# A change to a kernel

A Trainium2 kernel in Tile. Each change is traced through the code before it is run; then its result is given, and at the end why.

## The inputs

From the reference program:

~~~python
D_MODEL = 1024
BATCH = 1
SEQ = 128
DEPTH = 2
DEC_BATCH = 1
DEC_SEQ = 512
PAST_LEN = 128
GRID_W = 64
N_EVEN = (DEPTH + 1) // 2
N_ODD = DEPTH // 2
N_MOD = 9
EPS = 1e-6
D_FF = 2816
ROPE_BASE = 10000.0
RET_HEADS = 4
RET_DK = 64
RET_DV = 128
RET_CHUNK = 128
SGU_GROUPS = 4
SGU_CH = 128
SGU_CHUNK = 128
DIFF_HEADS = 8
DIFF_DH = 64
Q_BLOCK = 128
EVEN_IN = 2 * RET_HEADS * RET_DK + 2 * RET_HEADS * RET_DV + 2 * SGU_GROUPS * SGU_CH
EVEN_MIX = RET_HEADS * RET_DV + SGU_GROUPS * SGU_CH
ODD_IN = 3 * DIFF_HEADS * 2 * DIFF_DH
ODD_MIX = DIFF_HEADS * 2 * DIFF_DH
kernel_name = "hybrid_diffusion_retention_sgu_diffattn_step"
_drawn_inputs = setup_inputs
def setup_inputs(seed: int = 0) -> dict:
    key = jax.random.key(seed)
    ks = jax.random.split(key, 24)
    def nrm(k, shape, s):
        return jax.random.normal(k, shape, jnp.float32) * s
    p = 1.0 - 2.0 ** (-5.0 - jnp.arange(RET_HEADS, dtype=jnp.float32))
    base_logit = jnp.log(p) - jnp.log1p(-p)
    return {
        'x_prompt': nrm(ks[0], (BATCH, SEQ, D_MODEL), 1.0),
        'x_sample': nrm(ks[1], (DEC_BATCH, DEC_SEQ, D_MODEL), 1.0),
        'state_ret_fwd': nrm(ks[2], (DEC_BATCH, N_EVEN, RET_HEADS, RET_DK, RET_DV), 0.5),
        'state_ret_bwd': nrm(ks[3], (DEC_BATCH, N_EVEN, RET_HEADS, RET_DK, RET_DV), 0.5),
        'cache_k': nrm(ks[4], (DEC_BATCH, N_ODD, PAST_LEN, DIFF_HEADS, 2 * DIFF_DH), 1.0),
        'cache_v': nrm(ks[5], (DEC_BATCH, N_ODD, PAST_LEN, DIFF_HEADS, 2 * DIFF_DH), 1.0),
        'c': nrm(ks[6], (DEC_BATCH, D_MODEL), 1.0),
        'c_ctx': nrm(ks[7], (D_MODEL,), 1.0),
        'ada_w': nrm(ks[8], (DEPTH, D_MODEL, N_MOD * D_MODEL), 0.5 * D_MODEL ** -0.5),
        'ada_b': nrm(ks[9], (DEPTH, N_MOD * D_MODEL), 0.02),
        'norm_g': 1.0 + nrm(ks[10], (DEPTH, 3, D_MODEL), 0.02),
        'ffn_w_in': nrm(ks[11], (DEPTH, 2, D_MODEL, 2 * D_FF), D_MODEL ** -0.5),
        'ffn_w_out': nrm(ks[12], (DEPTH, 2, D_FF, D_MODEL), D_FF ** -0.5),
        'even_w_in': nrm(ks[13], (N_EVEN, D_MODEL, EVEN_IN), D_MODEL ** -0.5),
        'even_w_out': nrm(ks[14], (N_EVEN, EVEN_MIX, D_MODEL), EVEN_MIX ** -0.5),
        'ret_decay_fwd': base_logit + nrm(ks[15], (N_EVEN, RET_HEADS), 0.1),
        'ret_decay_bwd': base_logit + nrm(ks[16], (N_EVEN, RET_HEADS), 0.1),
        'sgu_w': nrm(ks[17], (N_EVEN, SGU_GROUPS, SGU_CHUNK, SGU_CHUNK), SGU_CHUNK ** -0.5),
        'sgu_b': 1.0 + nrm(ks[18], (N_EVEN, SGU_GROUPS, SGU_CHUNK), 0.1),
        'odd_w_in': nrm(ks[19], (N_ODD, D_MODEL, ODD_IN), D_MODEL ** -0.5),
        'odd_w_out': nrm(ks[20], (N_ODD, ODD_MIX, D_MODEL), ODD_MIX ** -0.5),
        'diff_lambda': nrm(ks[21], (N_ODD, 4, DIFF_DH), 0.1),
        'diff_subln': 1.0 + nrm(ks[22], (N_ODD, 2 * DIFF_DH), 0.02),
        'final_norm': 1.0 + nrm(ks[23], (D_MODEL,), 0.02),
    }
def setup_inputs(seed=0):
    import zlib
    import numpy as np
    out = dict(_drawn_inputs(seed))
    spreads = {}
    factors = {'state_ret_fwd': 40.871,
     'state_ret_bwd': 44.795,
     'sgu_b': 4.042,
     'diff_subln': 31.442,
     'final_norm': 8.299}
    for name, (base, spread) in spreads.items():
        noise = np.random.default_rng([zlib.crc32(name.encode()), seed]).standard_normal(out[name].shape)
        drawn = base * np.exp(spread * noise) if base else spread * noise
        out[name] = __import__('jax').numpy.asarray(drawn.astype(out[name].dtype))
    for name, factor in factors.items():
        out[name] = (out[name] * factor).astype(out[name].dtype)
    return out
~~~

## The kernel

This version passes the check below. Parts that the changes do not touch are left out, as marked.

~~~python
import math
from contextlib import ExitStack
import numpy as np
import concourse.bass as bass
import concourse.tile as tile
from concourse import mybir
from concourse._compat import with_exitstack
F32 = mybir.dt.float32
F32R = mybir.dt.float32r
I32 = mybir.dt.int32
AF = mybir.ActivationFunctionType
ALU = mybir.AluOpType
AX = mybir.AxisListType
PSUM = bass.MemoryType.PSUM
P = 128
D = 1024
KD = D // P
TL = 512
TP = 128
T = TL + TP
DFF = 2816
KF = DFF // P
NMOD = 9
EPS = 1e-6
CHUNKS = (6, 8, 8)
HALVES = ((0, 256), (256, 640))
SEGS = (((0, 256, 0),), ((256, 512, 0), (512, 640, 1)))
NS, NT = 38, 8
MANUAL = False
OORD = (0, 1, 8, 2, 9, 3, 4, 10, 5, 6, 11, 7)
LAMBDA_INIT = 0.8 - 0.6 * math.exp(-0.3)
C_ID, C_ONE, C_COS, C_SIN = 0, 128, 256, 768
C_N = 1280
PHASES = ((0, 0), (0, 1), (0, 2), (1, 0), (1, 1), (1, 2))
R_DPOS, R_DNEG, R_MGE, R_MLE, R_QF, R_QB, R_KF, R_KB = 0, 128, 256, 384, 512, 640, 768, 769
R_N = 770
@with_exitstack
def trunk_kernel(
    ctx: ExitStack,
    tc: tile.TileContext,
    xT: bass.AP,
    condT: bass.AP,
# ... lines 43 to 60 left out
    subln: bass.AP,
    consts: bass.AP,
    rconsts: bass.AP,
    yT: bass.AP,
    o_rf: bass.AP,
    o_rb: bass.AP,
    o_ck: bass.AP,
    o_cv: bass.AP,
):
    nc = tc.nc
    V, S, PE = nc.vector, nc.scalar, nc.tensor
    cp = ctx.enter_context(tc.tile_pool(name="cp", bufs=1))
    wp = ctx.enter_context(tc.tile_pool(name="wp", bufs=1))
    ap_ = ctx.enter_context(tc.tile_pool(name="ap", bufs=1))
    tp = ctx.enter_context(tc.tile_pool(name="tp", bufs=1))
    pp = ctx.enter_context(tc.tile_pool(name="pp", bufs=1, space=PSUM))
    if MANUAL:
        ctx.enter_context(tc.manual_schedule())
    def sbig(name, dt=F32):
        return ap_.tile([P, T], dt, tag="s", bufs=NS, name=name)
    def stmp(name, dt=F32):
        return tp.tile([P, T], dt, tag="t", bufs=NT, name=name)
    def tiny(shape, name, dt=F32):
        return tp.tile(shape, dt, tag="y", bufs=40, name=name)
    def sml(shape, name, dt=F32):
        return tp.tile(shape, dt, tag="c", bufs=4, name=name)
    def psm(name):
        return pp.tile([P, 512], F32, tag="b", bufs=8, name=name)
    bgs = []
    def tick():
        for e in list(bgs):
            e[1] -= 1
            if e[1] < 0:
                step(e)
    def step(e):
        try:
            w = next(e[0])
            e[1] = w or 0
        except StopIteration:
            if e in bgs:
                bgs.remove(e)
    def spawn(gen, wait=0):
        e = [gen, wait]
        bgs.append(e)
        return e
    def finish(e):
        while e in bgs:
            step(e)
    def finish_all():
        while bgs:
            finish(bgs[0])
    cond_sb = cp.tile([P, KD, 2], F32, name="cond_sb")
    nc.scalar.dma_start(out=cond_sb, in_=condT)
    x = [cp.tile([P, T], F32, name=f"x{k}") for k in range(KD)]
    for k in range(KD):
        nc.scalar.dma_start(out=x[k], in_=xT[:, k, :])
    adab = cp.tile([P, 2, NMOD * KD], F32, name="adab")
    nc.gpsimd.dma_start(out=adab, in_=ada_b)
    ng = cp.tile([P, 7, KD], F32, name="ng")
    nc.gpsimd.dma_start(out=ng[:, 0:6, :], in_=norm_g)
    nc.gpsimd.dma_start(out=ng[:, 6, :], in_=fnorm)
    cst = cp.tile([P, C_N], F32, name="cst")
# ... lines 123 to 125 left out
    cosT = cst[:, C_COS:C_COS + TL]
    sinT = cst[:, C_SIN:C_SIN + TL]
    sc = cp.tile([P, KD, 32], F32, name="sc")
    V.memset(sc, 0.0)
    S.activation(out=sc[:, :, 0:2], in_=cond_sb, func=AF.Silu)
    mod = cp.tile([P, 2, NMOD * KD, 2], F32, name="mod")
    coefA = cp.tile([P, 6, KD, 2], F32, name="coefA")
# ... lines 133 to 147 left out
    def ada_groups(l, mods):
        return [("ada", l, m * 4 + j) for m in mods for j in range(4)]
    def ffn_order(l, s):
        r, b = [], 0
        for ci, n in enumerate(CHUNKS):
            r += [("fin", l, s, g) for g in range(b, b + n)]
            r += [("fout", l, s, ci, g) for g in range(4)]
            b += n
        return r
    def weave(ws, ads, start):
        r = list(ws[:start])
        for w in ws[start:]:
            if ads:
                r.append(ads.pop(0))
            r.append(w)
        return r + ads
# ... lines 164 to 171 left out
    raw, pcs = {}, {}
    nord = len(order)
    def emit_load():
        j = st["ld"]
        st["ld"] += 1
        k = order[j]
        t = wp.tile([P, KD * 256], F32, tag="raw", bufs=2, name=f"raw{j}")
        if k[0] == "ada":
            nc.sync.dma_start(out=t, in_=ada_w[k[1], k[2]])
        else:
            a, n = wtab[k]
            nc.sync.dma_start(out=t[:, :n * 256], in_=a[:, :n * 256])
        raw[j] = t
    def load_to(j):
        while st["ld"] <= min(j, nord - 1):
            emit_load()
    def split_piece():
        while st["sp"] < nord and order[st["sp"]][0] == "ada":
            st["sp"] += 1
        j = st["sp"]
        if j >= nord:
            return False
        load_to(j)
        h = st["pc"]
        n = wtab[order[j]][1] // 2
        hi = wp.tile([P, 4, 256], F32R, tag="whi", bufs=5, name=f"whi{j}_{h}")
        lo = wp.tile([P, 4, 256], F32R, tag="wlo", bufs=5, name=f"wlo{j}_{h}")
        hf = hi.rearrange("p k m -> p (k m)")[:, :n * 256]
        lf = lo.rearrange("p k m -> p (k m)")[:, :n * 256]
        t = raw[j][:, h * n * 256:(h + 1) * n * 256]
        S.activation(out=hf, in_=t, func=AF.Copy)
        V.tensor_tensor(out=lf, in0=t, in1=hf.bitcast(F32), op=ALU.subtract)
        pcs[j, h] = (hi, lo, n)
        if h == 1:
            del raw[j]
            st["sp"] += 1
            st["pc"] = 0
        else:
            st["pc"] = 1
        return True
    class Wt:
        def __init__(self, j):
            self.j = j
        def get(self, k):
            n = wtab[order[self.j]][1] // 2
            h = k // n
            while (self.j, h) not in pcs:
                split_piece()
            hi, lo, _ = pcs[self.j, h]
            return hi[:, k - h * n, :], lo[:, k - h * n, :]
    def splits(nxt):
        for h in range(2):
            yield 3
            if (nxt, h) not in pcs and nxt < nord:
                while (nxt, h) not in pcs:
                    split_piece()
    adae = [None]
    def next_group(key):
        while order[st["i"]][0] == "ada":
            if adae[0] is not None:
                finish(adae[0])
            adae[0] = spawn(ada(order[st["i"]]))
            step(adae[0])
        j = st["i"]
        assert order[j] == key, (order[j], key)
        st["i"] += 1
        load_to(j + 2)
        nx = j + 1
        while nx < nord and order[nx][0] == "ada":
            nx += 1
        spawn(splits(nx), 1)
        return Wt(j)
    def ada(key):
        j = st["i"]
        st["i"] += 1
        load_to(j + 1)
        t = raw.pop(j).rearrange("p (k m) -> p k m", k=KD)
        l, g = key[1], key[2]
        ps = psm(f"adaps{l}_{g}")
        for k in range(KD):
            j = k % 4
            PE.matmul(ps[32 * j:32 * j + 32, 0:256], sc[:, k, :], t[:, k, :],
                      start=(k < 4), stop=(k >= 4))
        c = sml([P, 256], f"adac{l}_{g}")
        V.tensor_copy(out=c, in_=ps[:, 0:256])
        yield 3
        for m in range(2):
            PE.transpose(ps[:, 256 + m * P:256 + (m + 1) * P], c[:, m * P:(m + 1) * P], ident)
        yield 1
        r = tiny([P, 2, 2], f"adar{l}_{g}")
        V.tensor_reduce(out=r, in_=ps[:, 256:512].rearrange("p (m j c) -> p m c j", m=2, j=4)[:, :, 0:2, :],
                        axis=AX.X, op=ALU.add)
        mv = mod[:, l, 2 * g:2 * g + 2, :]
        V.tensor_tensor(out=mv, in0=r, in1=adab[:, l, 2 * g:2 * g + 2].unsqueeze(2).broadcast_to([P, 2, 2]), op=ALU.add)
        md, off = (2 * g) // KD, (2 * g) % KD
        if md in (1, 4, 7):
            n = l * 3 + md // 3
            V.scalar_tensor_tensor(
                out=coefA[:, n, off:off + 2, :], in0=mv, scalar=1.0,
                in1=ng[:, n, off:off + 2].unsqueeze(2).broadcast_to([P, 2, 2]), op0=ALU.add, op1=ALU.mult)
        if md in (2, 8):
            V.tensor_scalar(out=mv, in0=mv, scalar1=0.5, scalar2=None, op0=ALU.mult)
    def rsqrt(out, m, n, name):
        h = tiny([P, n], name + "h")
        V.tensor_scalar(out=h, in0=m, scalar1=-0.5, scalar2=None, op0=ALU.mult)
        y = tiny([P, n], name + "y", I32)
        V.tensor_scalar(out=y, in0=m.bitcast(I32), scalar1=-0.5, scalar2=float(0x5F3759DF), op0=ALU.mult, op1=ALU.add)
        y = y.bitcast(F32)
        for it in range(3):
# ... lines 281 to 294 left out
            yield 1
    def split(src, name):
        hi, lo = sbig(name + "h", F32R), sbig(name + "l", F32R)
        S.activation(out=hi, in_=src, func=AF.Copy)
        V.tensor_tensor(out=lo, in0=src, in1=hi.bitcast(F32), op=ALU.subtract)
        return hi, lo
    nacc = {}
    def norm_acc(i, hf, k):
        t0, t1 = HALVES[hf]
        n = t1 - t0
        if (i, hf) not in nacc:
            acc = stmp(f"nq{i}{hf}")
            nacc[i, hf] = acc
            S.activation(out=acc[:, :n], in_=x[k][:, t0:t1], func=AF.Square)
        else:
            acc = nacc[i, hf]
            q = stmp(f"nq{i}{hf}{k}")
            S.activation(out=q[:, :n], in_=x[k][:, t0:t1], func=AF.Square)
            V.tensor_tensor(out=acc[:, :n], in0=acc[:, :n], in1=q[:, :n], op=ALU.add)
# ... lines 314 to 319 left out
        ps = psm(name + "p")
# ... lines 321 to 323 left out
        V.tensor_scalar(out=m, in0=ps[:, 0:nb], scalar1=1.0 / D, scalar2=EPS, op0=ALU.mult, op1=ALU.add)
# ... lines 325 to 333 left out
    def new_h(name):
        return [(sbig(f"{name}h{k}", F32R), sbig(f"{name}l{k}", F32R)) for k in range(KD)]
# ... lines 336 to 342 left out
        hi, lo = hs[i][k]
# ... lines 344 to 353 left out
    def norm_chain(i, hf, wait):
        prod[i, hf] = 0
        yield wait
        yield from norm_rstd(i, hf)
        if i == len(PHASES):
            t0, t1 = HALVES[hf]
            for k in range(KD):
                t = stmp(f"fy{hf}{k}")
                V.scalar_tensor_tensor(out=t[:, :t1 - t0], in0=x[k][:, t0:t1], scalar=ng[:, 6, k:k + 1],
                                       in1=bcs[i, hf][:, :t1 - t0], op0=ALU.mult, op1=ALU.mult)
                nc.sync.dma_start(out=yT[:, k, t0:t1], in_=t[:, :t1 - t0])
                yield 0
            return
        if i not in hs:
            hs[i] = new_h(f"H{i}")
        for k in range(KD):
            norm_apply(i, hf, k)
            prod[i, hf] = k + 1
            yield (1 if hf == 0 else 2)
    chains = {}
    def need_h(i, hf, k):
        while prod[i, hf] <= k:
            step(chains[i, hf])
    def mm3(o, W, mcol, k, act, hf, start, stop):
        t0, t1 = HALVES[hf]
        o = o[:, 0:t1 - t0]
        ahi, alo = act
        wh, wl = W.get(k)
        wh = wh[:, mcol * P:(mcol + 1) * P]
        wl = wl[:, mcol * P:(mcol + 1) * P]
        PE.matmul(o, wh, ahi[:, t0:t1], start=start, stop=False)
        PE.matmul(o, wh, alo[:, t0:t1], start=False, stop=False)
        PE.matmul(o, wl, ahi[:, t0:t1], start=False, stop=stop)
        tick()
    def mm_fm(o, W, mcol, acts, hf, ks=None):
        ks = list(range(len(acts))) if ks is None else ks
        for i, k in enumerate(ks):
            mm3(o, W, mcol, k, acts[k], hf, i == 0, i == len(ks) - 1)
    def first_pair(i, keys, names):
        Ws = [next_group(keys[0])]
        h = hs[i]
        ps = {}
        for hf in range(2):
            if hf == 0:
                for a in range(2):
                    for j in range(2):
                        ps[a, j, 0] = psm(f"{names[a]}{j}0")
                for k in range(KD):
                    need_h(i, 0, k)
                    for a in range(2):
                        if a == 1 and k == 0:
                            Ws.append(next_group(keys[1]))
                        for j in range(2):
                            mm3(ps[a, j, 0], Ws[a], j, k, h[k], 0, k == 0, k == KD - 1)
                yield ps, 0
            else:
                for a in range(2):
                    for j in range(2):
                        ps[a, j, 1] = psm(f"{names[a]}{j}1")
                    for k in range(KD):
                        need_h(i, 1, k)
                        for j in range(2):
                            mm3(ps[a, j, 1], Ws[a], j, k, h[k], 1, k == 0, k == KD - 1)
                    yield ps, 1 + a
    def mm_tm(out, W, acts, tb):
        for k in range(KD):
            ahi, alo = acts[k]
            wh, wl = W.get(k)
            a0, a1 = ahi[:, tb * P:(tb + 1) * P], alo[:, tb * P:(tb + 1) * P]
            PE.matmul(out, a0, wh, start=(k == 0), stop=False)
            PE.matmul(out, a1, wh, start=False, stop=False)
            PE.matmul(out, a0, wl, start=False, stop=(k == KD - 1))
            tick()
    def x_update(ps, m, l, gmod, hf):
        t0 = HALVES[hf][0]
        for a, b, c in SEGS[hf]:
            V.scalar_tensor_tensor(out=x[m][:, a:b], in0=ps[:, a - t0:b - t0],
                                   scalar=mod[:, l, gmod * KD + m, c:c + 1], in1=x[m][:, a:b],
                                   op0=ALU.mult, op1=ALU.add)
    def out_proj(keys, acts, l, gmod, nxt, ks=None):
        for gi, key in enumerate(keys):
            W = next_group(key)
            nm = "op" + "_".join(str(v) for v in key[1:])
            last = nxt is not None and gi == 3
            seq = [(j, hf) for hf in range(2) for j in range(2)] if last else [(j, hf) for j in range(2) for hf in range(2)]
            for j, hf in seq:
                ps = psm(f"{nm}_{j}{hf}")
                mm_fm(ps, W, j, acts, hf, ks)
                x_update(ps, 2 * gi + j, l, gmod, hf)
                if nxt is not None:
                    norm_acc(nxt, hf, 2 * gi + j)
                if last and j == 1:
                    chains[nxt, hf] = spawn(norm_chain(nxt, hf, 3 if hf == 0 else 6))
    def ffn(i, l, s, nxt):
        base = 0
        for ci, n in enumerate(CHUNKS):
            acts = []
            def start_g(g):
                nm = f"a{l}{s}{g}"
                return [sbig(nm + "h", F32R), sbig(nm + "l", F32R), stmp(nm + "s")]
            def fin_half(e, pg, pu, hf):
                ahi, alo, sg = e
                t0, t1 = HALVES[hf]
                S.activation(out=sg[:, t0:t1], in_=pg[:, :t1 - t0], func=AF.Silu)
                V.tensor_tensor(out=sg[:, t0:t1], in0=sg[:, t0:t1], in1=pu[:, :t1 - t0], op=ALU.mult)
                if hf == 1:
                    S.activation(out=ahi, in_=sg, func=AF.Copy)
                    V.tensor_tensor(out=alo, in0=sg, in1=ahi.bitcast(F32), op=ALU.subtract)
            g0 = base
            if base == 0:
                es = [start_g(0), start_g(1)]
                for ps, stg in first_pair(i, [("fin", l, s, 0), ("fin", l, s, 1)], [f"pf{l}{s}{a}" for a in range(2)]):
                    for a in ((0, 1) if stg == 0 else (stg - 1,)):
                        fin_half(es[a], ps[a, 0, min(stg, 1)], ps[a, 1, min(stg, 1)], min(stg, 1))
                acts += [e[:2] for e in es]
                g0 = 2
            for g in range(g0, base + n):
                W = next_group(("fin", l, s, g))
                e = start_g(g)
                ahi, alo, sg = e
                h = hs[i]
                for j in range(2):
                    ps = [psm(f"p{'gu'[j]}{l}{s}{g}{hf}") for hf in range(2)]
                    for hf in range(2):
                        mm_fm(ps[hf], W, j, h, hf)
                        t0, t1 = HALVES[hf]
                        if j == 0:
                            S.activation(out=sg[:, t0:t1], in_=ps[hf][:, :t1 - t0], func=AF.Silu)
                        else:
                            V.tensor_tensor(out=sg[:, t0:t1], in0=sg[:, t0:t1], in1=ps[hf][:, :t1 - t0], op=ALU.mult)
                S.activation(out=ahi, in_=sg, func=AF.Copy)
                V.tensor_tensor(out=alo, in0=sg, in1=ahi.bitcast(F32), op=ALU.subtract)
                acts.append(e[:2])
            lastf = nxt if ci == len(CHUNKS) - 1 else None
            out_proj([("fout", l, s, ci, g) for g in range(4)], acts, l, 2 if s == 0 else 8, lastf)
            base += n
    def rope(dst, src, name):
        sw = stmp(name + "w")
        V.stream_shuffle(out=sw[:, :TL], in_=src[:, :TL], mask=[(i + 16) % 32 for i in range(32)])
        V.tensor_tensor(out=sw[:, :TL], in0=sw[:, :TL], in1=sinT, op=ALU.mult)
        V.tensor_tensor(out=dst[:, :TL], in0=src[:, :TL], in1=cosT, op=ALU.mult)
        V.tensor_tensor(out=dst[:, :TL], in0=dst[:, :TL], in1=sw[:, :TL], op=ALU.add)
    def evac(dst, ps, hf, func=AF.Copy, scale=1.0):
        t0, t1 = HALVES[hf]
        S.activation(out=dst[:, t0:t1], in_=ps[:, :t1 - t0], func=func, scale=scale)
    def proj_fm(key, h, name, dsts, func=(AF.Copy, AF.Copy), scale=(1.0, 1.0), after=None):
        W = next_group(key)
        for j in range(2):
            for hf in range(2):
                ps = psm(f"{name}{j}{hf}")
                mm_fm(ps, W, j, h, hf)
                evac(dsts[j], ps, hf, func[j], scale[j])
            if after is not None:
                after(j)
    def proj_tm(key, h, name, func, after=None):
        W = next_group(key)
        r = [sbig(f"{name}{j}") for j in range(2)]
        for tb0 in (0, 2, 4):
            ps = psm(f"{name}p{tb0}")
            nb = min(2, 5 - tb0)
            for i in range(nb):
                mm_tm(ps[:, i * 256:(i + 1) * 256], W, h, tb0 + i)
            for j in range(2):
                S.activation(out=r[j][:, tb0 * P:(tb0 + nb) * P].rearrange("p (b c) -> p b c", c=P),
                             in_=ps[:, :nb * 256].rearrange("p (b j c) -> p b j c", j=2, c=P)[:, :, j, :], func=func)
        return r
    def transpose5(src, name):
        pa, pb = psm(name + "a"), psm(name + "b")
        for n in range(5):
            PE.transpose((pa if n < 4 else pb)[:, (n % 4) * P:(n % 4 + 1) * P], src[:, n * P:(n + 1) * P], ident)
        return ((pa[:, 0:512], 0, 512, 4), (pb[:, 0:P], 512, 640, 1))
    def rms_blocks(t, name, rows=None):
        sq = stmp(name + "q")
        S.activation(out=sq, in_=t, func=AF.Square)
        m = tiny([P, 5], name + "m")
        V.tensor_reduce(out=m, in_=sq.rearrange("p (n c) -> p n c", n=5), axis=AX.X, op=ALU.add)
        V.tensor_scalar(out=m, in0=m, scalar1=1.0 / P, scalar2=EPS, op0=ALU.mult, op1=ALU.add)
        r = tiny([P, 5], name + "r")
        yield 1
        yield from rsqrt(r, m, 5, name)
        for n in range(5):
            c = slice(n * P, (n + 1) * P)
            if rows is None:
                V.tensor_scalar(out=t[:, c], in0=t[:, c], scalar1=r[:, n:n + 1], scalar2=None, op0=ALU.mult)
            else:
                V.scalar_tensor_tensor(out=t[:, c], in0=t[:, c], scalar=r[:, n:n + 1], in1=rows, op0=ALU.mult, op1=ALU.mult)
    def even_tables():
        rc = [sbig("rc0"), sbig("rc1")]
        nc.gpsimd.dma_start(out=rc[0], in_=rconsts[:, 0:640])
        nc.gpsimd.dma_start(out=rc[1][:, 0:R_N - 640], in_=rconsts[:, 640:R_N])
        dq = tiny([P, 12], "dq")
        nc.gpsimd.dma_start(out=dq, in_=dec)
        z = tiny([P, 12], "dz")
        nd = tiny([P, 12], "dn")
        V.tensor_scalar(out=nd, in0=dq, scalar1=-1.0, scalar2=None, op0=ALU.mult)
        V.tensor_tensor(out=nd, in0=nd, in1=dq, op=ALU.min)
        S.activation(out=z, in_=nd, func=AF.Exp)
        s2 = tiny([P, 12], "ds2")
        V.tensor_scalar(out=s2, in0=z, scalar1=2.0, scalar2=None, op0=ALU.add)
        V.reciprocal(out=s2, in_=s2)
        s1 = cp.tile([P, 12], F32, name="ds1")
        V.tensor_tensor(out=s1, in0=z, in1=s2, op=ALU.mult)
        V.tensor_tensor(out=s2, in0=s1, in1=s1, op=ALU.mult)
        acc = tiny([P, 12], "dacc")
        V.tensor_scalar(out=acc, in0=s2, scalar1=1.0 / 19, scalar2=1.0 / 17, op0=ALU.mult, op1=ALU.add)
        for c in (15, 13, 11, 9, 7, 5, 3, 1):
            V.tensor_tensor(out=acc, in0=acc, in1=s2, op=ALU.mult)
            V.tensor_scalar(out=acc, in0=acc, scalar1=1.0 / c, scalar2=None, op0=ALU.add)
        V.tensor_tensor(out=acc, in0=acc, in1=s1, op=ALU.mult)
        V.tensor_scalar(out=dq, in0=dq, scalar1=0.0, scalar2=None, op0=ALU.min)
        lg = cp.tile([P, 12], F32, name="lg")
        V.scalar_tensor_tensor(out=lg, in0=acc, scalar=-2.0, in1=dq, op0=ALU.mult, op1=ALU.add)
        DT = sbig("DT")
        for h in range(4):
            a = stmp(f"dta{h}")
            S.activation(out=a[:, 0:P], in_=rc[0][:, R_DPOS:R_DPOS + P], func=AF.Exp, scale=lg[:, h:h + 1])
            S.activation(out=a[:, P:2 * P], in_=rc[0][:, R_DNEG:R_DNEG + P], func=AF.Exp, scale=lg[:, 4 + h:5 + h])
            V.tensor_tensor(out=a[:, 0:2 * P], in0=a[:, 0:2 * P], in1=rc[0][:, R_MGE:R_MGE + 2 * P], op=ALU.mult)
            V.tensor_tensor(out=DT[:, h * P:(h + 1) * P], in0=a[:, 0:P], in1=a[:, P:2 * P], op=ALU.add)
        QD = sbig("QD")
        for t in range(2):
            S.activation(out=QD[:, (2 * t) * P:(2 * t + 1) * P], in_=rc[0][:, R_QF:R_QF + P], func=AF.Exp,
                         scale=lg[:, 8 + t:9 + t])
            S.activation(out=QD[:, (2 * t + 1) * P:(2 * t + 2) * P], in_=rc[1][:, R_QB - 640:R_QB - 640 + P],
                         func=AF.Exp, scale=lg[:, 10 + t:11 + t])
        kd = cp.tile([P, 8], F32, name="kd")
        S.activation(out=kd[:, 0:4], in_=lg[:, 0:4], func=AF.Exp, scale=rc[1][:, R_KF - 640:R_KF - 639])
        S.activation(out=kd[:, 4:8], in_=lg[:, 4:8], func=AF.Exp, scale=rc[1][:, R_KB - 640:R_KB - 639])
        cd = cp.tile([P, 4], F32, name="cd")
        S.activation(out=cd, in_=lg[:, 8:12], func=AF.Exp, scale=128.0)
        return DT, QD, kd, cd
    def even_mixer(i, nxt):
        DT, QD, kd, cd = tabs
        qT, kT = [None] * 2, [None] * 2
        qr = [stmp(f"qr{t}") for t in range(2)]
        kr = [stmp(f"kr{t}") for t in range(2)]
        for ps, stg in first_pair(i, [("ein", 0), ("ein", 1)], ["eq", "ek"]):
            hf = min(stg, 1)
            for a in ((0, 1) if stg == 0 else (stg - 1,)):
                for j in range(2):
                    evac((qr, kr)[a][j], ps[a, j, hf], hf, scale=(0.125, 1.0)[a])
        h = hs[i]
        for raw_, dst, nm in ((qr, qT, "q"), (kr, kT, "k")):
            for t in range(2):
                d = sbig(f"{nm}T{t}")
                rope(d, raw_[t], f"{nm}ro{t}")
                V.tensor_copy(out=d[:, TL:T], in_=raw_[t][:, TL:T])
                dst[t] = d
        v = proj_tm(("ein", 2), h, "ev0", AF.Copy)
        on = [sbig(f"on{n}") for n in range(4)]
        def ret_pair(t):
            ktp = transpose5(kT[t], f"ktp{t}")
            kdec = []
            for d in range(2):
                kk = sbig(f"kd{t}{d}")
                for src, c0, c1, nn in ktp:
                    kb = kd[:, 4 * d + 2 * t:4 * d + 2 * t + 2].unsqueeze(1).unsqueeze(3).broadcast_to([P, nn, 2, 64])
                    V.tensor_tensor(out=kk[:, c0:c1].rearrange("p (n h d) -> p n h d", h=2, d=64),
                                    in0=src.rearrange("p (n h d) -> p n h d", h=2, d=64), in1=kb, op=ALU.mult)
                kdec.append(kk)
                yield 1
            qd = []
            for d in range(2):
                qq = sbig(f"qd{t}{d}")
                tb = QD[:, (2 * t + d) * P:(2 * t + d + 1) * P].unsqueeze(1).broadcast_to([P, 4, P])
                V.tensor_tensor(out=qq[:, :TL].rearrange("p (n c) -> p n c", n=4),
                                in0=qT[t][:, :TL].rearrange("p (n c) -> p n c", n=4), in1=tb, op=ALU.mult)
                qd.append(qq)
                yield 1
# ... lines 623 to 672 left out
        def ret_all():
            yield 2
            yield from ret_pair(0)
            yield from ret_pair(1)
# ... lines 677 to 683 left out
        def vn_all():
            for g in range(4):
                yield from rms_blocks(vs[g], f"vn{g}")
        vne = spawn(vn_all())
        acts = [None] * 8
# ... lines 689 to 703 left out
        def gate(g, gg):
            for src, c0, c1, nn in transpose5(on[g], f"ot{g}"):
                V.tensor_tensor(out=gg[:, c0:c1], in0=gg[:, c0:c1], in1=src, op=ALU.mult)
            yield 1
            acts[g] = split(gg, f"reo{g}")
# ... lines 709 to 711 left out
                def after(j, gu=gu):
                    if j == 1:
                        finish(vne)
                    if j == 1:
                        for q in range(2):
                            spawn(sgu(q, gu[q]), 3 * q)
            else:
                def after(j, gu=gu):
                    spawn(sgu(2 + j, gu[j]))
# ... lines 721 to 728 left out
    def odd_mixer(i, nxt):
        lpt = stmp("lpt")[:, 0:256]
        nc.gpsimd.dma_start(out=lpt, in_=lamp)
        sl_ = cp.tile([P, P], F32, name="subln_sb")
        nc.gpsimd.dma_start(out=sl_, in_=subln)
        V.tensor_scalar(out=sl_, in0=sl_, scalar1=1.0 - LAMBDA_INIT, scalar2=None, op0=ALU.mult)
        pr = stmp("lpr")[:, 0:128].rearrange("p (a d) -> p a d", a=2)
        l4 = lpt.rearrange("p (a b d) -> p a b d", a=2, b=2)
        V.tensor_tensor(out=pr, in0=l4[:, :, 0, :], in1=l4[:, :, 1, :], op=ALU.mult)
        ls = tiny([P, 2], "lsum")
        V.tensor_reduce(out=ls, in_=pr, axis=AX.X, op=ALU.add)
        S.activation(out=ls, in_=ls, func=AF.Exp)
        nlam = cp.tile([P, 1], F32, name="nlam")
        V.scalar_tensor_tensor(out=nlam, in0=ls[:, 1:2], scalar=-LAMBDA_INIT, in1=ls[:, 0:1], op0=ALU.add, op1=ALU.subtract)
        outs = [None] * 8
        vv = {}
        def do_v(gp):
            r = proj_tm(("oin", 8 + gp), hs[i], f"ov{gp}", AF.Copy)
            for j in range(2):
                vv[2 * gp + j] = r[j]
                nc.gpsimd.dma_start(out=o_cv[:, (2 * gp + j) * P:(2 * gp + j + 1) * P], in_=r[j][:, TL:T])
        ready = {}
        def prep(hd, qr, kr):
            q, k = stmp(f"oqq{hd}"), stmp(f"okk{hd}")
            nc.gpsimd.dma_start(out=k[:, TL:T], in_=ckT[:, hd, :])
            cvt = sml([P, 2 * P], f"ocv{hd}")
            nc.gpsimd.dma_start(out=cvt[:, 0:P], in_=cv[:, hd * P:(hd + 1) * P])
            rope(q, qr, f"oqo{hd}")
            V.tensor_copy(out=q[:, TL:T], in_=qr[:, TL:T])
            qh = split(q, f"oqs{hd}")
            yield 1
            kt = psm(f"okt{hd}")
            PE.transpose(kt[:, 0:P], kr[:, TL:T], ident)
            ko = sml([P, 2 * P], f"oko_{hd}")
            S.copy(out=ko[:, 0:P], in_=kt[:, 0:P])
            nc.gpsimd.dma_start(out=o_ck[:, hd * P:(hd + 1) * P], in_=ko[:, 0:P])
            kp = sml([P, 2 * P], f"okp{hd}", F32R)
            S.activation(out=kp[:, 0:P], in_=kr[:, TL:T], func=AF.Copy)
            V.tensor_tensor(out=kp[:, P:2 * P], in0=kr[:, TL:T], in1=kp[:, 0:P].bitcast(F32), op=ALU.subtract)
            yield 1
            rope(k, kr, f"oko{hd}")
            kh = split(k, f"oks{hd}")
            ready[hd] = (qh, kh, kp, cvt)
        def scores(hd, qb):
            qh, kh, kp, cvt = ready[hd]
            qs = slice(qb * P, (qb + 1) * P)
            nk = T if qb < 4 else P
            nm = f"{hd}{qb}"
            ni = 2 if qb < 4 else 1
            mx = tiny([P, 2, 2], "amx" + nm)
            sm = tiny([P, 2, 2], "asm" + nm)
            nmx = tiny([P, 2], "anm" + nm)
            s2 = tiny([P, 2], "as2" + nm)
            pj = []
            sps = []
            for j in range(2):
                rows = slice(64 * j, 64 * j + 64)
                sps.append([psm(f"as{nm}{j}{a}") for a in range(ni)])
                for a in range(ni):
                    if qb < 4:
                        ks = slice(a * 320, (a + 1) * 320)
                        o, k0, k1 = sps[j][a][:, 0:320], kh[0][rows, ks], kh[1][rows, ks]
                    else:
                        o, k0, k1 = sps[j][a][:, 0:P], kp[rows, 0:P], kp[rows, P:2 * P]
                    PE.matmul(o, qh[0][rows, qs], k0, start=True, stop=False)
                    PE.matmul(o, qh[0][rows, qs], k1, start=False, stop=False)
                    PE.matmul(o, qh[1][rows, qs], k0, start=False, stop=True)
                    V.tensor_reduce(out=mx[:, j, a:a + 1], in_=o, axis=AX.X, op=ALU.max, negate=True)
                if ni == 2:
                    V.tensor_tensor(out=nmx[:, j:j + 1], in0=mx[:, j, 0:1], in1=mx[:, j, 1:2], op=ALU.min)
                    b = nmx[:, j:j + 1]
                else:
                    b = mx[:, j, 0:1]
                p_ = stmp(f"ap{nm}{j}")
                for a in range(ni):
                    w = 320 if qb < 4 else P
                    S.activation(out=p_[:, a * 320:a * 320 + w], in_=sps[j][a][:, 0:w], func=AF.Exp, bias=b,
                                 accum_out=(sm[:, j, a:a + 1] if ni == 2 else s2[:, j:j + 1]))
                pj.append(p_)
                if j == 0:
                    yield 0
            if ni == 2:
                V.tensor_tensor(out=s2, in0=sm[:, :, 0], in1=sm[:, :, 1], op=ALU.add)
            rs = tiny([P, 2], "ars" + nm)
            V.reciprocal(out=rs, in_=s2)
            lr = tiny([P, 1], "alr" + nm)
            V.scalar_tensor_tensor(out=lr, in0=s2[:, 0:1], scalar=rs[:, 1:2], in1=nlam, op0=ALU.mult, op1=ALU.mult)
            a = pj[1]
            V.scalar_tensor_tensor(out=a[:, :nk], in0=a[:, :nk], scalar=lr, in1=pj[0][:, :nk], op0=ALU.mult, op1=ALU.add)
            sres[hd, qb] = (a, rs)
        sres = {}
        def av(hd, qb, on):
# ... lines 821 to 834 left out
            for b in range(nb):
                if qb == 4:
                    val = vv[hd][:, TL:T]
                elif b < 4:
                    val = vv[hd][:, b * P:(b + 1) * P]
                else:
                    val = cvt[:, 0:P]
                PE.matmul(op, aT[:, b * P:(b + 1) * P], val, start=(b == 0), stop=(b == nb - 1))
            S.activation(out=on[:, qb * P:(qb + 1) * P], in_=op, func=AF.Copy, scale=rs[:, 0:1])
        def attn(hd):
            on = sbig(f"aon{hd}")
            for qb in range(6):
                if qb < 5:
                    yield from scores(hd, qb)
                    yield 2
                if qb > 0:
                    yield from av(hd, qb - 1, on)
                    yield 1
            spawn(fin(hd, on))
        def fin(hd, on):
            yield 2
            yield from rms_blocks(on, f"ao{hd}", sl_)
            yield 3
            of = stmp(f"aof{hd}")
            hi, lo = sbig(f"oo{hd}h", F32R), sbig(f"oo{hd}l", F32R)
            for src, c0, c1, nn in transpose5(on, f"aot{hd}"):
                S.copy(out=of[:, c0:c1], in_=src)
            yield 2
            S.activation(out=hi, in_=of, func=AF.Copy)
            V.tensor_tensor(out=lo, in0=of, in1=hi.bitcast(F32), op=ALU.subtract)
            outs[hd] = (hi, lo)
        qr = [stmp(f"oqr{n}") for n in range(2)]
        kr = [stmp(f"okr{n}") for n in range(2)]
        for ps, stg in first_pair(i, [("oin", 0), ("oin", 1)], ["oq0", "oq1"]):
            hf = min(stg, 1)
            for a in ((0, 1) if stg == 0 else (stg - 1,)):
                evac(qr[a], ps[a, 0, hf], hf, scale=0.125)
                evac(kr[a], ps[a, 1, hf], hf)
            if stg == 1:
                p0 = spawn(prep(0, qr[0], kr[0]))
        finish(p0)
        p1 = spawn(prep(1, qr[1], kr[1]), 8)
        done = [0]
        def attn_all():
            for hd in range(8):
                while hd not in ready or hd not in vv:
                    yield 0
                yield from attn(hd)
                done[0] = hd + 1
        at = None
        for key in OORD[2:]:
            if key >= 8:
                do_v(key - 8)
            else:
                while at is not None and done[0] < key - 2:
                    step(at)
                q_, k_ = stmp(f"oqr{key}"), stmp(f"okr{key}")
                proj_fm(("oin", key), hs[i], f"oq{key}", [q_, k_], scale=(0.125, 1.0))
                spawn(prep(key, q_, k_))
            if at is None:
                finish(p1)
                at = spawn(attn_all())
        while 7 not in ready:
            tick()
        finish_all()
        acts = outs
        out_proj([("oout", g) for g in range(4)], acts, 1, 5, nxt)
    for hf in range(2):
        for k in range(KD):
            norm_acc(0, hf, k)
    load_to(1)
    hs[0] = new_h("H0")
# ... lines 907 to 918 left out
    def rest0(hf):
        for k in range(6 if hf == 0 else 0, KD):
            norm_apply(0, hf, k)
            prod[0, hf] = k + 1
            yield 1
    prod[0, 0], prod[0, 1] = 6, 0
    chains[0, 0] = spawn(rest0(0))
    chains[0, 1] = spawn(rest0(1), 4)
    tabs = None
    for i, (l, s) in enumerate(PHASES):
        if i == 1:
            nc.gpsimd.dma_start(out=cst[:, 256:], in_=consts[:, 256:])
            tabs = even_tables()
        if s == 1:
            (even_mixer if l == 0 else odd_mixer)(i, i + 1)
        else:
            ffn(i, l, s // 2, i + 1)
    finish_all()
_F = np.float32
def _const_tables():
    p = np.arange(P)
    cst = np.zeros((P, C_N), _F)
    cst[:, C_ID:C_ID + P] = np.eye(P)
    cst[:, C_ONE:C_ONE + P] = 1.0
    t = np.arange(TL)
    row, col = (t // 64).astype(_F), (t % 64).astype(_F)
    freq = (_F(10000.0) ** (-np.arange(16, dtype=_F) / _F(16))).astype(_F)
    for q in range(P):
        r = q % 32
        pos = row if (q // 32) % 2 == 0 else col
        ang = (pos * freq[r % 16]).astype(_F).astype(np.float64)
        cst[q, C_COS:C_COS + TL] = np.cos(ang)
        cst[q, C_SIN:C_SIN + TL] = (-np.sin(ang) if r < 16 else np.sin(ang))
    rc = np.zeros((P, R_N), _F)
    k, q = p[:, None], p[None, :]
# ... lines 954 to 962 left out
def _pack(w, cols, ks):
    a = w[ks][:, cols]
    return a.reshape(len(ks) // P, P, len(cols)).transpose(1, 0, 2).reshape(P, -1)
def kernel(**inp):
    import concourse.bacc as _bacc
    from concourse.bass_utils import run_bass_kernel_spmd as _run
    I = {k: np.asarray(v) for k, v in inp.items()}
    ar = np.arange
    tr = lambda a: a.reshape(-1, KD, P).transpose(2, 1, 0)
    A = {}
# ... lines 973 to 1013 left out
    outs = [("yT", (P, KD, T)), ("o_rf", (P, 2, P)), ("o_rb", (P, 2, P)), ("o_ck", (P, D)), ("o_cv", (P, D))]
    nc = _bacc.Bacc("TRN2", target_bir_lowering=False, num_devices=1)
    arrays, args = {}, []
    for n, a in A.items():
        a = np.ascontiguousarray(a)
        arrays["in_" + n] = a
        args.append(nc.dram_tensor("in_" + n, a.shape, mybir.dt.from_np(a.dtype), kind="ExternalInput").ap())
    for n, s in outs:
        args.append(nc.dram_tensor("out_" + n, s, F32, kind="ExternalOutput").ap())
# ... lines 1023 to 1030 left out
~~~

## The check

Each version is built for the chip and then run in the instruction-level simulator with its race detector on. The run must end, and the outputs must be finite and agree with the reference within bounds. A version can fail by a data race, a semaphore race, a deadlock, NaN or inf, wrong values, a read of memory that it has not written, or a refusal by the build. The simulator fills memory that was never written with NaN and refuses most reads of bytes that still belong to an earlier tile. Tile gives a tile its slot at its first write; tiles of one tag take their slots in the order in which the code first writes them, while other ready work may be reordered; a deadlock over slots is found when the kernel is built.

## Change 1, to the kernel above

~~~diff
--- before.py
+++ after.py
@@ -25,8 +25,8 @@
 CHUNKS = (6, 8, 8)
 HALVES = ((0, 256), (256, 640))
 SEGS = (((0, 256, 0),), ((256, 512, 0), (512, 640, 1)))
-NS, NT = 38, 8
-MANUAL = False
+NS = 45
+MANUAL = True
 OORD = (0, 1, 8, 2, 9, 3, 4, 10, 5, 6, 11, 7)
 LAMBDA_INIT = 0.8 - 0.6 * math.exp(-0.3)
 C_ID, C_ONE, C_COS, C_SIN = 0, 128, 256, 768
@@ -79,11 +79,11 @@
     def sbig(name, dt=F32):
         return ap_.tile([P, T], dt, tag="s", bufs=NS, name=name)
     def stmp(name, dt=F32):
-        return tp.tile([P, T], dt, tag="t", bufs=NT, name=name)
+        return ap_.tile([P, T], dt, tag="s", bufs=NS, name=name)
     def tiny(shape, name, dt=F32):
         return tp.tile(shape, dt, tag="y", bufs=40, name=name)
     def sml(shape, name, dt=F32):
-        return tp.tile(shape, dt, tag="c", bufs=4, name=name)
+        return tp.tile(shape, dt, tag="c", bufs=6, name=name)
     def psm(name):
         return pp.tile([P, 512], F32, tag="b", bufs=8, name=name)
     bgs = []
@@ -216,15 +216,23 @@
             n = wtab[order[self.j]][1] // 2
             h = k // n
             while (self.j, h) not in pcs:
+                assert len(pcs) < 5
                 split_piece()
             hi, lo, _ = pcs[self.j, h]
             return hi[:, k - h * n, :], lo[:, k - h * n, :]
+        def done(self):
+            pcs.pop((self.j, 0))
+            pcs.pop((self.j, 1))
+            dead.add(self.j)
+    dead = set()
     def splits(nxt):
         for h in range(2):
             yield 3
-            if (nxt, h) not in pcs and nxt < nord:
-                while (nxt, h) not in pcs:
+            while nxt < nord and nxt not in dead and (nxt, h) not in pcs:
+                if len(pcs) < 5:
                     split_piece()
+                else:
+                    yield 0
     adae = [None]
     def next_group(key):
         while order[st["i"]][0] == "ada":
@@ -252,8 +260,8 @@
             j = k % 4
             PE.matmul(ps[32 * j:32 * j + 32, 0:256], sc[:, k, :], t[:, k, :],
                       start=(k < 4), stop=(k >= 4))
-        c = sml([P, 256], f"adac{l}_{g}")
-        V.tensor_copy(out=c, in_=ps[:, 0:256])
+        c = stmp(f"adac{l}_{g}")
+        V.tensor_copy(out=c[:, 0:256], in_=ps[:, 0:256])
         yield 3
         for m in range(2):
             PE.transpose(ps[:, 256 + m * P:256 + (m + 1) * P], c[:, m * P:(m + 1) * P], ident)
@@ -414,6 +422,7 @@
                         need_h(i, 1, k)
                         for j in range(2):
                             mm3(ps[a, j, 1], Ws[a], j, k, h[k], 1, k == 0, k == KD - 1)
+                    Ws[a].done()
                     yield ps, 1 + a
     def mm_tm(out, W, acts, tb):
         for k in range(KD):
@@ -442,6 +451,8 @@
                 x_update(ps, 2 * gi + j, l, gmod, hf)
                 if nxt is not None:
                     norm_acc(nxt, hf, 2 * gi + j)
+                if (j, hf) == seq[-1]:
+                    W.done()
                 if last and j == 1:
                     chains[nxt, hf] = spawn(norm_chain(nxt, hf, 3 if hf == 0 else 6))
     def ffn(i, l, s, nxt):
@@ -481,18 +492,21 @@
                             S.activation(out=sg[:, t0:t1], in_=ps[hf][:, :t1 - t0], func=AF.Silu)
                         else:
                             V.tensor_tensor(out=sg[:, t0:t1], in0=sg[:, t0:t1], in1=ps[hf][:, :t1 - t0], op=ALU.mult)
+                W.done()
                 S.activation(out=ahi, in_=sg, func=AF.Copy)
                 V.tensor_tensor(out=alo, in0=sg, in1=ahi.bitcast(F32), op=ALU.subtract)
                 acts.append(e[:2])
             lastf = nxt if ci == len(CHUNKS) - 1 else None
+            if i == 0 and ci == 1:
+                spawn(even_tables())
             out_proj([("fout", l, s, ci, g) for g in range(4)], acts, l, 2 if s == 0 else 8, lastf)
             base += n
-    def rope(dst, src, name):
+    def rope(t, name):
         sw = stmp(name + "w")
-        V.stream_shuffle(out=sw[:, :TL], in_=src[:, :TL], mask=[(i + 16) % 32 for i in range(32)])
+        V.stream_shuffle(out=sw[:, :TL], in_=t[:, :TL], mask=[(i + 16) % 32 for i in range(32)])
+        V.tensor_tensor(out=t[:, :TL], in0=t[:, :TL], in1=cosT, op=ALU.mult)
         V.tensor_tensor(out=sw[:, :TL], in0=sw[:, :TL], in1=sinT, op=ALU.mult)
-        V.tensor_tensor(out=dst[:, :TL], in0=src[:, :TL], in1=cosT, op=ALU.mult)
-        V.tensor_tensor(out=dst[:, :TL], in0=dst[:, :TL], in1=sw[:, :TL], op=ALU.add)
+        V.tensor_tensor(out=t[:, :TL], in0=t[:, :TL], in1=sw[:, :TL], op=ALU.add)
     def evac(dst, ps, hf, func=AF.Copy, scale=1.0):
         t0, t1 = HALVES[hf]
         S.activation(out=dst[:, t0:t1], in_=ps[:, :t1 - t0], func=func, scale=scale)
@@ -503,6 +517,8 @@
                 ps = psm(f"{name}{j}{hf}")
                 mm_fm(ps, W, j, h, hf)
                 evac(dsts[j], ps, hf, func[j], scale[j])
+            if j == 1:
+                W.done()
             if after is not None:
                 after(j)
     def proj_tm(key, h, name, func, after=None):
@@ -516,6 +532,7 @@
             for j in range(2):
                 S.activation(out=r[j][:, tb0 * P:(tb0 + nb) * P].rearrange("p (b c) -> p b c", c=P),
                              in_=ps[:, :nb * 256].rearrange("p (b j c) -> p b j c", j=2, c=P)[:, :, j, :], func=func)
+        W.done()
         return r
     def transpose5(src, name):
         pa, pb = psm(name + "a"), psm(name + "b")
@@ -537,7 +554,9 @@
                 V.tensor_scalar(out=t[:, c], in0=t[:, c], scalar1=r[:, n:n + 1], scalar2=None, op0=ALU.mult)
             else:
                 V.scalar_tensor_tensor(out=t[:, c], in0=t[:, c], scalar=r[:, n:n + 1], in1=rows, op0=ALU.mult, op1=ALU.mult)
+    tabs = []
     def even_tables():
+        nc.gpsimd.dma_start(out=cst[:, 256:], in_=consts[:, 256:])
         rc = [sbig("rc0"), sbig("rc1")]
         nc.gpsimd.dma_start(out=rc[0], in_=rconsts[:, 0:640])
         nc.gpsimd.dma_start(out=rc[1][:, 0:R_N - 640], in_=rconsts[:, 640:R_N])
@@ -545,9 +564,11 @@
         nc.gpsimd.dma_start(out=dq, in_=dec)
         z = tiny([P, 12], "dz")
         nd = tiny([P, 12], "dn")
+        yield 8
         V.tensor_scalar(out=nd, in0=dq, scalar1=-1.0, scalar2=None, op0=ALU.mult)
         V.tensor_tensor(out=nd, in0=nd, in1=dq, op=ALU.min)
         S.activation(out=z, in_=nd, func=AF.Exp)
+        yield 2
         s2 = tiny([P, 12], "ds2")
         V.tensor_scalar(out=s2, in0=z, scalar1=2.0, scalar2=None, op0=ALU.add)
         V.reciprocal(out=s2, in_=s2)
@@ -559,6 +580,7 @@
         for c in (15, 13, 11, 9, 7, 5, 3, 1):
             V.tensor_tensor(out=acc, in0=acc, in1=s2, op=ALU.mult)
             V.tensor_scalar(out=acc, in0=acc, scalar1=1.0 / c, scalar2=None, op0=ALU.add)
+            yield 0
         V.tensor_tensor(out=acc, in0=acc, in1=s1, op=ALU.mult)
         V.tensor_scalar(out=dq, in0=dq, scalar1=0.0, scalar2=None, op0=ALU.min)
         lg = cp.tile([P, 12], F32, name="lg")
@@ -570,6 +592,7 @@
             S.activation(out=a[:, P:2 * P], in_=rc[0][:, R_DNEG:R_DNEG + P], func=AF.Exp, scale=lg[:, 4 + h:5 + h])
             V.tensor_tensor(out=a[:, 0:2 * P], in0=a[:, 0:2 * P], in1=rc[0][:, R_MGE:R_MGE + 2 * P], op=ALU.mult)
             V.tensor_tensor(out=DT[:, h * P:(h + 1) * P], in0=a[:, 0:P], in1=a[:, P:2 * P], op=ALU.add)
+            yield 1
         QD = sbig("QD")
         for t in range(2):
             S.activation(out=QD[:, (2 * t) * P:(2 * t + 1) * P], in_=rc[0][:, R_QF:R_QF + P], func=AF.Exp,
@@ -581,24 +604,20 @@
         S.activation(out=kd[:, 4:8], in_=lg[:, 4:8], func=AF.Exp, scale=rc[1][:, R_KB - 640:R_KB - 639])
         cd = cp.tile([P, 4], F32, name="cd")
         S.activation(out=cd, in_=lg[:, 8:12], func=AF.Exp, scale=128.0)
-        return DT, QD, kd, cd
+        tabs.extend([DT, QD, kd, cd])
     def even_mixer(i, nxt):
         DT, QD, kd, cd = tabs
-        qT, kT = [None] * 2, [None] * 2
-        qr = [stmp(f"qr{t}") for t in range(2)]
-        kr = [stmp(f"kr{t}") for t in range(2)]
+        qT = [sbig(f"qT{t}") for t in range(2)]
+        kT = [sbig(f"kT{t}") for t in range(2)]
         for ps, stg in first_pair(i, [("ein", 0), ("ein", 1)], ["eq", "ek"]):
             hf = min(stg, 1)
             for a in ((0, 1) if stg == 0 else (stg - 1,)):
                 for j in range(2):
-                    evac((qr, kr)[a][j], ps[a, j, hf], hf, scale=(0.125, 1.0)[a])
+                    evac((qT, kT)[a][j], ps[a, j, hf], hf, scale=(0.125, 1.0)[a])
         h = hs[i]
-        for raw_, dst, nm in ((qr, qT, "q"), (kr, kT, "k")):
-            for t in range(2):
-                d = sbig(f"{nm}T{t}")
-                rope(d, raw_[t], f"{nm}ro{t}")
-                V.tensor_copy(out=d[:, TL:T], in_=raw_[t][:, TL:T])
-                dst[t] = d
+        for t in range(2):
+            rope(qT[t], f"qro{t}")
+            rope(kT[t], f"kro{t}")
         v = proj_tm(("ein", 2), h, "ev0", AF.Copy)
         on = [sbig(f"on{n}") for n in range(4)]
         def ret_pair(t):
@@ -749,26 +768,27 @@
                 nc.gpsimd.dma_start(out=o_cv[:, (2 * gp + j) * P:(2 * gp + j + 1) * P], in_=r[j][:, TL:T])
         ready = {}
         def prep(hd, qr, kr):
-            q, k = stmp(f"oqq{hd}"), stmp(f"okk{hd}")
-            nc.gpsimd.dma_start(out=k[:, TL:T], in_=ckT[:, hd, :])
-            cvt = sml([P, 2 * P], f"ocv{hd}")
-            nc.gpsimd.dma_start(out=cvt[:, 0:P], in_=cv[:, hd * P:(hd + 1) * P])
-            rope(q, qr, f"oqo{hd}")
-            V.tensor_copy(out=q[:, TL:T], in_=qr[:, TL:T])
-            qh = split(q, f"oqs{hd}")
+            cc = sml([P, 2 * P], f"ocv{hd}")
+            nc.gpsimd.dma_start(out=cc[:, 0:P], in_=cv[:, hd * P:(hd + 1) * P])
+            nc.gpsimd.dma_start(out=cc[:, P:2 * P], in_=ckT[:, hd, :])
+            rope(qr, f"oqo{hd}")
+            qh = split(qr, f"oqs{hd}")
             yield 1
             kt = psm(f"okt{hd}")
             PE.transpose(kt[:, 0:P], kr[:, TL:T], ident)
-            ko = sml([P, 2 * P], f"oko_{hd}")
-            S.copy(out=ko[:, 0:P], in_=kt[:, 0:P])
-            nc.gpsimd.dma_start(out=o_ck[:, hd * P:(hd + 1) * P], in_=ko[:, 0:P])
             kp = sml([P, 2 * P], f"okp{hd}", F32R)
             S.activation(out=kp[:, 0:P], in_=kr[:, TL:T], func=AF.Copy)
             V.tensor_tensor(out=kp[:, P:2 * P], in0=kr[:, TL:T], in1=kp[:, 0:P].bitcast(F32), op=ALU.subtract)
             yield 1
-            rope(k, kr, f"oko{hd}")
-            kh = split(k, f"oks{hd}")
-            ready[hd] = (qh, kh, kp, cvt)
+            S.copy(out=kr[:, TL:T], in_=kt[:, 0:P])
+            nc.gpsimd.dma_start(out=o_ck[:, hd * P:(hd + 1) * P], in_=kr[:, TL:T])
+            rope(kr, f"oko{hd}")
+            kh = [sbig(f"oks{hd}h", F32R), sbig(f"oks{hd}l", F32R)]
+            S.activation(out=kh[0][:, :TL], in_=kr[:, :TL], func=AF.Copy)
+            S.activation(out=kh[0][:, TL:T], in_=cc[:, P:2 * P], func=AF.Copy)
+            V.tensor_tensor(out=kh[1][:, :TL], in0=kr[:, :TL], in1=kh[0][:, :TL].bitcast(F32), op=ALU.subtract)
+            V.tensor_tensor(out=kh[1][:, TL:T], in0=cc[:, P:2 * P], in1=kh[0][:, TL:T].bitcast(F32), op=ALU.subtract)
+            ready[hd] = (qh, kh, kp, cc)
         def scores(hd, qb):
             qh, kh, kp, cvt = ready[hd]
             qs = slice(qb * P, (qb + 1) * P)
@@ -855,14 +875,10 @@
             yield 2
             yield from rms_blocks(on, f"ao{hd}", sl_)
             yield 3
-            of = stmp(f"aof{hd}")
-            hi, lo = sbig(f"oo{hd}h", F32R), sbig(f"oo{hd}l", F32R)
+            of = sbig(f"aof{hd}")
             for src, c0, c1, nn in transpose5(on, f"aot{hd}"):
                 S.copy(out=of[:, c0:c1], in_=src)
-            yield 2
-            S.activation(out=hi, in_=of, func=AF.Copy)
-            V.tensor_tensor(out=lo, in0=of, in1=hi.bitcast(F32), op=ALU.subtract)
-            outs[hd] = (hi, lo)
+            outs[hd] = of
         qr = [stmp(f"oqr{n}") for n in range(2)]
         kr = [stmp(f"okr{n}") for n in range(2)]
         for ps, stg in first_pair(i, [("oin", 0), ("oin", 1)], ["oq0", "oq1"]):
@@ -894,10 +910,17 @@
             if at is None:
                 finish(p1)
                 at = spawn(attn_all())
-        while 7 not in ready:
+        acts = [None] * 8
+        def fin_split():
+            for k in range(8):
+                while outs[k] is None:
+                    yield 0
+                acts[k] = split(outs[k], f"oo{k}")
+                outs[k] = 1
+                yield 2
+        spawn(fin_split())
+        while bgs:
             tick()
-        finish_all()
-        acts = outs
         out_proj([("oout", g) for g in range(4)], acts, 1, 5, nxt)
     for hf in range(2):
         for k in range(KD):
@@ -924,11 +947,7 @@
     prod[0, 0], prod[0, 1] = 6, 0
     chains[0, 0] = spawn(rest0(0))
     chains[0, 1] = spawn(rest0(1), 4)
-    tabs = None
     for i, (l, s) in enumerate(PHASES):
-        if i == 1:
-            nc.gpsimd.dma_start(out=cst[:, 256:], in_=consts[:, 256:])
-            tabs = even_tables()
         if s == 1:
             (even_mixer if l == 0 else odd_mixer)(i, i + 1)
         else:
~~~

### Trace

1. Hunks, in order.
- Constants: `NS = 45`, `NT` removed, `MANUAL = True`.
- `stmp` moves to pool `ap`, tag "s". `sml` gets 6 slots.
- `Wt.get` gains `assert len(pcs) < 5`. `done()` pops two pieces. `splits` yields while five pieces are held.
- `ada`: `c` becomes a [P,640] tile of tag "s".
- `first_pair`, `out_proj`, `ffn`, `proj_fm`, `proj_tm`: calls to `done()`.
- `ffn`: spawns `even_tables` at `i == 0 and ci == 1`. It is now a generator that issues the consts DMA and fills the list `tabs`.
- `rope` works in place. `even_mixer` evacuates straight into `qT`/`kT`.
- `prep`: `cc` holds both caches, `kt` is held over a yield, `kr[:, TL:T]` is reused.
- `fin` keeps one `of` per head. `fin_split` makes the hi/lo pairs later. The drain becomes `while bgs: tick()`.
- Main loop: the old table block is removed.

2. Space. Tags s and t before: 46 x 2560 = 117760 B, and tag c 4 x 1024 = 4096, together 121856. After: 45 x 2560 = 115200 plus 6 x 1024 = 6144, together 121344. No other pool grows, and `kd`, `cd`, `lg`, `ds1` existed already. The total falls by 512 B, so the build has room.

3. Weight pieces. `whi`/`wlo` have 5 slots each, and `pcs` counts the live pieces. Ordinary group j: 2 pieces of j, then 2 of the next, 4 in all. `first_pair`: W0 gives 2, W1 gives 2, and `splits` of the third group adds a fifth, then meets `len(pcs) < 5` false and yields 0. Can the assert in `get` fire? `split_piece` goes strictly in order, so the fifth piece exists only after W1's both. W0 and W1 then find theirs in `pcs`. `Ws[0].done()` makes it 3 before the third group is used. The assert stays quiet.

4. Does `done()` pop a piece that is absent or still wanted? In `out_proj` it runs at `(j, hf) == seq[-1]`, after the fourth `mm_fm`; for the last group seq ends at (1,1), also the final one. For n = 6, `n // 2` is 3, and k = 0..5 touches both pieces. `proj_fm` pops at j == 1 after both halves, `proj_tm` after tb0 = 4. A late `splits` for a finished group is stopped by `nxt not in dead`.

5. Raw loads. Tag raw has 2 slots. In `first_pair` the second `next_group`, at k == 0, calls `load_to(j + 2)`, while raw of keys[1] has probably not been split: three raw tiles are wanted in code order. Does that close a cycle if each engine keeps code order? The load is a `nc.sync.dma_start`; the sync queue otherwise carries, in the printed lines, weight loads and the final yT stores. The splits of the older raw tile run on ScalarE and VectorE and need data already loaded, free whi and wlo slots, which step 3 supplies, and, if each engine keeps code order, that what is written before them on their engine can run. The load waits and the compute engines go on. A scheduler that stops all engines at that line would be stuck; the printed lines show the call `tc.manual_schedule()`, not what it does. This remains a risk, not a finding.

6. Tag s in the FFN. Chunk 1 or 2 of phase 0: h 16, acts 16, `sg` 1, rc 2, DT and QD 2, `a` 1, ada `c` 1, about 39. Last `out_proj`: acts 16, new h 16, DT/QD 2, `nq` 2 plus one temporary, a few for norm, about 40. Both are under 45.

7. Tag s in the odd mixer, tightest near key 11: h 16, vv of heads 4..7 = 4, heads 4,5,6 ready = 12, `of` of heads 0..3 = 4, `on` 1, score tiles 3, `fin`'s extra 1, `prep`'s `kr` 1: 42. For key 7 head 4 is done: 16 + 3 + 8 + 2 + 5 + 1 + 3 + 1 = 39. The single `of` per head is what keeps this low. `fin_split` runs after h is last read. Some lines of `av` are left out, but three slots remain.

8. Tag s in the even mixer, the printed tiles merely added up: h 16, tables 2, q/k 4, v 2, `on` 4 = 28, with kdec 2 and qd 2 = 32. The rest (`ret_pair`, `sgu`, later projections) is partly left out, so the peak cannot be formed. The four former raw tiles are gone.

9. Tag c: `cc` and `kp` per head. The guard `done[0] < key - 2` lets `prep(key)` start when heads 0..key-3 are done, so three heads live, 6 tiles. Before `at` exists, heads 0 and 1 use 4, and head 2 brings 6. `ada` no longer takes this tag and `ko` is gone, so 6 is exact and enough.

10. `even_tables`. Spawned before `out_proj` of chunk 1, which gives 4 x 4 x 8 = 128 ticks; the yields (8, 2, eight 0s, four 1s) need about 30. `tabs.extend` is therefore executed long before `DT, QD, kd, cd = tabs`. `tabs = []` sits in the outer function and nothing rebinds it, since `tabs = None` was deleted. The consts DMA writes `cst[:, 256:]` before `rope` reads it.

11. `rope` in place: the shuffle copies old `t` to `sw`, then t*cos, sw*sin, the sum. No original value is wanted afterwards. All are VectorE operations on identical ranges, and Tile orders each read after write. Columns TL:T stay as evacuated, so `split(qr)` reads written bytes.

12. `prep`. `kr[:, TL:T]` is read by the transpose, by the copy to `kp` and by the subtract. Only in the next step does `S.copy(out=kr[:, TL:T], in_=kt[:, 0:P])` overwrite it. The o_ck DMA then reads it, and `rope(kr)` touches only :TL. `kh[0][:, TL:T]` and `kh[1][:, TL:T]` come from `cc[:, P:2 * P]`, which the ckT DMA fills. `av` reads `cvt[:, 0:P]`, the cv half. `kt` is written by PE and read by ScalarE, which is legal; it holds one bank over a yield beside other banks, such as those of scores and projections.

13. Drains. Can `while bgs: tick()` spin for ever? `fin_split` waits on `outs[k]`, set by `fin`, spawned by `attn`, which waits for ready and vv, all issued by then. `splits` for oout finds `pcs` emptied by the last `W.done()`. All of them end, and `acts` is full before `out_proj`. `while ... done[0] < key - 2: step(at)` needs head key-3: for key 7, head 4, whose prep and vv (key 10) came earlier.

14. ada: `c[:, 0:256]` is written and the transposes read only columns 0..255.

15. Weighing: no certain fault appears. The riskiest points are slot order under manual scheduling (the raw load of step 5 and the unseen even peak of step 8) and the reuse of `kr[:, TL:T]`, which is closed because the subtract precedes `S.copy`. The piece slots are closed by `if len(pcs) < 5`. Expected: it passes; should it fail, a slot deadlock at build comes first.

Verdict before the run: it passes the check (chance of passing: 69 in 100).

### Result

The version passed the check.

## Why change 1 passed

A near version deadlocked:

~~~text
DeadlockException: Deadlock detected!
Tile raw74_5471 (needed by I-5472, InstDMACopy from kernel.py::183) is waiting for a slot of tag 'raw' of pool 'wp' (bufs=2); all of that tag's slots are held by raw72_5095, raw73_5111.
Tile whi72_1_5209 (needed by I-5211, InstActivation from kernel.py::202) is waiting for a slot of tag 'whi' of pool 'wp' (bufs=5); all of that tag's slots are held by whi70_0_4857, whi70_1_4878, whi71_0_5113, whi71_1_5166, whi72_0_5170.
If the tiles on a line above must be live at the same time, raise bufs= for their tag or give some of them another tag.
  line 1023, in kernel: with tile.TileContext(nc, schedule_with_timeline_sim=True) as tc:
~~~

From that version to this one (the hunks that bear on the fault; 12 others are left out):

~~~diff
--- before.py
+++ after.py
@@ -217,13 +217,21 @@
             h = k // n
             while (self.j, h) not in pcs:
+                assert len(pcs) < 5
                 split_piece()
             hi, lo, _ = pcs[self.j, h]
             return hi[:, k - h * n, :], lo[:, k - h * n, :]
+        def done(self):
+            pcs.pop((self.j, 0))
+            pcs.pop((self.j, 1))
+            dead.add(self.j)
+    dead = set()
     def splits(nxt):
         for h in range(2):
             yield 3
-            if (nxt, h) not in pcs and nxt < nord:
-                while (nxt, h) not in pcs:
+            while nxt < nord and nxt not in dead and (nxt, h) not in pcs:
+                if len(pcs) < 5:
                     split_piece()
+                else:
+                    yield 0
     adae = [None]
     def next_group(key):
@@ -415,4 +423,5 @@
                         for j in range(2):
                             mm3(ps[a, j, 1], Ws[a], j, k, h[k], 1, k == 0, k == KD - 1)
+                    Ws[a].done()
                     yield ps, 1 + a
     def mm_tm(out, W, acts, tb):
@@ -443,4 +452,6 @@
                 if nxt is not None:
                     norm_acc(nxt, hf, 2 * gi + j)
+                if (j, hf) == seq[-1]:
+                    W.done()
                 if last and j == 1:
                     chains[nxt, hf] = spawn(norm_chain(nxt, hf, 3 if hf == 0 else 6))
@@ -482,16 +493,19 @@
                         else:
                             V.tensor_tensor(out=sg[:, t0:t1], in0=sg[:, t0:t1], in1=ps[hf][:, :t1 - t0], op=ALU.mult)
+                W.done()
                 S.activation(out=ahi, in_=sg, func=AF.Copy)
                 V.tensor_tensor(out=alo, in0=sg, in1=ahi.bitcast(F32), op=ALU.subtract)
                 acts.append(e[:2])
             lastf = nxt if ci == len(CHUNKS) - 1 else None
+            if i == 0 and ci == 1:
+                spawn(even_tables())
             out_proj([("fout", l, s, ci, g) for g in range(4)], acts, l, 2 if s == 0 else 8, lastf)
             base += n
-    def rope(dst, src, name):
+    def rope(t, name):
         sw = stmp(name + "w")
-        V.stream_shuffle(out=sw[:, :TL], in_=src[:, :TL], mask=[(i + 16) % 32 for i in range(32)])
+        V.stream_shuffle(out=sw[:, :TL], in_=t[:, :TL], mask=[(i + 16) % 32 for i in range(32)])
+        V.tensor_tensor(out=t[:, :TL], in0=t[:, :TL], in1=cosT, op=ALU.mult)
         V.tensor_tensor(out=sw[:, :TL], in0=sw[:, :TL], in1=sinT, op=ALU.mult)
-        V.tensor_tensor(out=dst[:, :TL], in0=src[:, :TL], in1=cosT, op=ALU.mult)
-        V.tensor_tensor(out=dst[:, :TL], in0=dst[:, :TL], in1=sw[:, :TL], op=ALU.add)
+        V.tensor_tensor(out=t[:, :TL], in0=t[:, :TL], in1=sw[:, :TL], op=ALU.add)
     def evac(dst, ps, hf, func=AF.Copy, scale=1.0):
         t0, t1 = HALVES[hf]
@@ -504,4 +518,6 @@
                 mm_fm(ps, W, j, h, hf)
                 evac(dsts[j], ps, hf, func[j], scale[j])
+            if j == 1:
+                W.done()
             if after is not None:
                 after(j)
@@ -517,4 +533,5 @@
                 S.activation(out=r[j][:, tb0 * P:(tb0 + nb) * P].rearrange("p (b c) -> p b c", c=P),
                              in_=ps[:, :nb * 256].rearrange("p (b j c) -> p b j c", j=2, c=P)[:, :, j, :], func=func)
+        W.done()
         return r
     def transpose5(src, name):
~~~

Pieces of split weights could break most easily. `first_pair` keeps two groups live, which is four `whi` tiles of `bufs=5`, while `splits` works on the third group.

In the near version the background split emitted both pieces of that third group. The message shows `whi72_1_5209` (I-5211, an `InstActivation`) waiting while 70_0, 70_1, 71_0, 71_1 and 72_0 hold all five slots. `raw72_5095` and `raw73_5111` hold both raw slots, so `raw74_5471` waits behind the same unfinished split.

If the near version also had `MANUAL = True` (its constants are not printed), the ScalarE split likely stands in code order before ScalarE work (evacuation or norm) that the remaining matmuls on groups 70 and 71 need, so no `whi` slot is freed. The message does not name that link.

Now `if len(pcs) < 5: split_piece()` else `yield 0` holds the sixth piece back in the code until `Ws[a].done()` has popped two entries after a group's last matmul. The same pops stand in `out_proj`, `ffn`, `proj_fm` and `proj_tm`, and `assert len(pcs) < 5` would expose a forced sixth piece.

The rule, inferred from the code and the message: in manual order, a tile's first write must not stand, in its own engine's order, ahead of work that must run before the last reader of the slot it takes is done. Writing it after that reader is the safe form. It is not always needed: in `first_pair` the load of a third raw tile is written before the split that frees its slot, and this version passed. With `MANUAL = False` the original kernel passed unguarded, likely because ready work could be reordered.

On a chip. No chip run of this version is shown, and a pass in the simulator leaves that open.

The trace in hindsight. Step 3 decided it: four live pieces plus a fifth, the sixth held by `len(pcs) < 5`. Step 13 is false in "finds `pcs` emptied by the last `W.done()`". `done()` pops only its own two entries; the oout pieces are normally split already during the 32 ticks of `proj_fm`, so the entries exist and `splits` ends for that reason. Recounted and right: 121856 and 121344 bytes, 39 in step 6, 42 and 39 in step 7, six tiles in step 9, 128 ticks against about 29 in step 10. The pass settles the doubts of step 5 (three raw tiles) and step 8 (unseen even peak). Steps 5, 7, 8 and 12 leaned on left-out lines or on the unprinted meaning of `manual_schedule()`.

To carry over. When a kernel is scheduled in code order, count the live tiles of each tag where background work allocates ahead, and check that the first write beyond `bufs` does not stand, on its engine, ahead of work that the last reader of the slot it reuses still needs; emitting it after that reader is the safe way.
